# A change to a kernel

A Trainium2 kernel in raw Bass. Each change is traced through the code before it is run; then its result is given, and at the end why.

## The inputs

From the reference program:

~~~python
D_MODEL = 1024
BATCH = 1
SEQ = 256
DEPTH = 2
CTX_LEN = 256
GRID_W = 64
HEAD_DIM = 64
NA_WIDTH = D_MODEL // 2
NA_HEADS = NA_WIDTH // HEAD_DIM
NA_WIN_ROWS = 8
NA_WIN_COLS = 16
NA_QCB = 16
NA_KCB = 32
RW_WIDTH = D_MODEL // 4
RW_HEADS = RW_WIDTH // HEAD_DIM
RW_DECAY_RANK = 64
RW_A_RANK = 64
RW_GATE_RANK = 128
RW_LORA = RW_DECAY_RANK + RW_A_RANK + RW_GATE_RANK
RW_IN = 3 * RW_WIDTH + 2 * RW_LORA
RW_GN_EPS = 64e-5
CV_WIDTH = D_MODEL // 4
CV_CONV_LEN = 31
MIX_WIDTH = NA_WIDTH + RW_WIDTH + CV_WIDTH
IN_WIDTH = 3 * NA_WIDTH + RW_IN + 2 * CV_WIDTH
D_FF = 2816
N_EXPERTS = 8
TOP_K = 2
D_FF_EXPERT = 3584
MOE_BLOCK = 128
N_DENSE_LAYERS = (DEPTH + 1) // 2
N_MOE_LAYERS = DEPTH // 2
RMS_EPS = 1e-6
LN_EPS = 1e-5
D_MIX = D_MODEL
N_Q_HEADS = 8
N_KV_HEADS = 2
GQA_GROUP = N_Q_HEADS // N_KV_HEADS
ATTN_W = N_Q_HEADS * HEAD_DIM
KV_W = N_KV_HEADS * HEAD_DIM
N_SG_HEADS = 4
SG_W = N_SG_HEADS * HEAD_DIM
SG_CHUNK = 128
N_CONV_GROUPS = 4
CONV_K = 3
Q_BLOCK = 128
def setup_inputs(seed=0):
    out = dict(first_inputs(seed))
    for name, value in second_inputs(seed + 1).items():
        if name != "x":
            out[name + "_2"] = value
    return out
def setup_inputs(seed=0):
    import zlib
    import numpy as np
    out = dict(_drawn_inputs(seed))
    spreads = {}
    factors = {'norm1_g': 4.32,
     'na_rpb': 8.0,
     'rw_w2': 3.552,
     'rw_k_k': 3.847,
     'rw_k_a': 3.358,
     'rw_gn_g': 5.64,
     'rw_gn_b': 5.291,
     'cv_dw_b': 4.106,
     'cv_ln_g': 8.0,
     'cv_ln_b': 6.199,
     'norm1_g_2': 3.796,
     'q_norm_g_2': 86.993,
     'k_norm_g_2': 83.574,
     'sg_norm_g_2': 45.24,
     'norm2_g_2': 19.362,
     'norm2_g': 3.282,
     'sg_b_2': 4.489}
    for name, (base, spread) in spreads.items():
        noise = np.random.default_rng([zlib.crc32(name.encode()), seed]).standard_normal(out[name].shape)
        drawn = base * np.exp(spread * noise) if base else spread * noise
        out[name] = jnp.asarray(drawn.astype(out[name].dtype))
    for name, factor in factors.items():
        out[name] = (out[name] * factor).astype(out[name].dtype)
    return out
~~~

## The kernel

This version passes the check below. Parts that the changes do not touch are left out, as marked.

~~~python
from contextlib import ExitStack
import numpy as np
import concourse.bass as bass
from concourse import mybir
F32 = mybir.dt.float32
F32R = mybir.dt.float32r
ACT = mybir.ActivationFunctionType
ALU = mybir.AluOpType
AX = mybir.AxisListType
P = 128
D = 1024
KT = D // P
CTX, LAT = 256, 256
T = CTX + LAT
DH = 64
DEPTH = 2
NA_H, NA_W = 8, 512
RW_W, RW_IN = 256, 1280
CV_TAPS, CV_PAD = 31, 15
D_FF, D_FFE, N_EXP = 2816, 3584, 8
# ... lines 21 to 23 left out
RING = 6
CH = 64
NCH = T // CH
NEG = -1.0e30
FF_UNITS, FFE_UNITS = D_FF // UNIT, D_FFE // UNIT
# ... lines 29 to 47 left out
CON = {}
# ... lines 49 to 54 left out
    CON[_name] = (_at, _at + _n)
    _at += _n
CON_COLS = _at
EPS_RMS, EPS_LN, EPS_GN, EPS_KK = 0, 1, 2, 3
# ... lines 59 to 61 left out
        lo, hi = CON[name]
# ... lines 63 to 73 left out
    two = lambda f, b: [f, f, b, b]
# ... lines 75 to 81 left out
    axis, half, freq = f // 32, (f % 32) // 16, f % 16
    inv = (1.0 / (10000.0 ** (np.arange(16, dtype=np.float32) * np.float32(2.0) / np.float32(32)))).astype(np.float32)
    tok = np.arange(LAT)
# ... lines 85 to 96 left out
    lo, _ = CON["eps"]
    for at, v in ((EPS_RMS, 1e-6), (EPS_LN, 1e-5), (EPS_GN, 64e-5), (EPS_KK, 1e-12)):
# ... lines 99 to 110 left out
    def one(self, name):
        assert self.names[self.i] == name, (self.names[self.i], name)
        self.i += 1
        return self.s.one()
    def at(self, name):
        return self.s.at(self.names.index(name) + 1)
# ... lines 117 to 119 left out
    def one(self, times=1):
        self.m += times
        return 1
    def at(self, k):
        return max(self.n + k, 0) if isinstance(k, int) else k + self.n
def build(nc, parts, xt_in, ct_in, con_in, par1_in, par2_in, lora_in, gate2_in, router_in, bias_in,
          sgw_in, sgb_in, out):
    ctx = ExitStack()
    sb = lambda name, cols: ctx.enter_context(nc.sbuf_tensor(name, [P, cols], F32))
    sems = {}
    def S(name):
        if name not in sems:
            sems[name] = Signal(ctx.enter_context(nc.semaphore(name)))
        return sems[name]
# ... lines 134 to 137 left out
    con = sb("constants", CON_COLS)
# ... lines 139 to 146 left out
    banks = ctx.enter_context(nc.psum_tensor("banks", [P, 8 * 512], F32))
# ... lines 148 to 152 left out
    v3 = lambda a, n: a.rearrange("p (a b) -> p a b", a=n)
    xT, hT, mixT = (v3(b[:, :], KT) for b in (x_buf, h_buf, mix_buf))
    bank = lambda i: banks[:, i * 512:(i + 1) * 512]
    C = lambda name: con[:, CON[name][0]:CON[name][1]]
    Q1 = lambda l, name, i: par1[l][:, P1[name][0] + i:P1[name][0] + i + 1]
    Q2 = lambda l, name, i: par2[l][:, P2[name][0] + i:P2[name][0] + i + 1]
    eps = lambda i: con[:, CON["eps"][0] + i:CON["eps"][0] + i + 1]
# ... lines 160 to 163 left out
        def __init__(self, at=0, buf=None, size=ARENA):
            self.at, self.buf, self.size = at, buf or arena, size
        def take(self, cols, n=None):
            a = self.buf[:, self.at:self.at + cols]
            self.at += cols
            assert self.at <= self.size, self.at
            return v3(a, n) if n else a
        def take_split(self, cols, n=None):
# ... lines 172 to 174 left out
    block = ctx.enter_context(nc.Block())
    loaded = [S(f"part_loaded_{i}") for i in range(RING)]
    used = S("parts_used")
    stream = {"put": 0, "got": 0, "skew": 0, "ahead": 0}
# ... lines 179 to 187 left out
        def _(pe):
            meet(pe)
        @block.scalar
        def _(act):
            meet(act)
        @block.vector
        def _(dve):
            meet(dve)
        @block.gpsimd
        def _(pool):
            meet(pool)
# ... lines 199 to 202 left out
        for _ in range(count):
# ... lines 204 to 222 left out
    def split_high(act, high, n, m, i=None, times=1):
        goal, depth = 16 * (n // RING + 1), high.shape[1]
# ... lines 225 to 230 left out
    def split_low(dve, high, n, m, i=None, times=1):
        goal = m + 1 - stream["ahead"]
        dve.wait_ge(w_high.h, w_high.at(goal) if i is None else w_high.at(i * RING + goal))
        dve.tensor_tensor(low_slots[:, n % RING, :], slots[:, n % RING, :], high[:, m % high.shape[1], :].bitcast(F32),
                          ALU.subtract).then_inc(w_low.h, w_low.one(times))
    def take_split_part(pe, high, n, m, i=None):
        goal = m + 1 - stream["ahead"]
        pe.wait_ge(w_low.h, w_low.at(goal) if i is None else w_low.at(i * RING + goal))
        return high[:, m % high.shape[1], :], low_slots[:, n % RING, :]
    AHEAD = 2
    class Ahead:
        def __init__(self, high, taken, split_here, shared=False):
# ... lines 243 to 250 left out
        def split_low(self, dve):
            for j in range(AHEAD):
                n = self.first + j
                dve.wait_ge(w_high.h, w_high.at(self.here + j + 1))
                dve.tensor_tensor(low_slots[:, n % RING, :], slots[:, n % RING, :], self.high[:, j, :].bitcast(F32),
                                  ALU.subtract).then_inc(w_low.h, w_low.one())
    halves_of = {"h": (hT, v3(mix_split[:, :], KT), v3(h_split[:, :], KT)),
                 "mix": (mixT, v3(h_split[:, :], KT), v3(mix_split[:, :], KT))}
    t_high, t_low = S("tokens_high"), S("tokens_low")
# ... lines 260 to 269 left out
        def square(self, act, k, cols=None, last=True):
# ... lines 271 to 276 left out
        def sum(self, pe, k, before=0):
            pe.wait_ge(self.squared.h, self.squared.at(before + k + 1))
            mm = pe.matmul(bank(MEAN)[:, 0:self.hi - self.lo], C("mean_d"), self.sq[:, k, :], start=k == 0, stop=k == KT - 1)
            if k == KT - 1:
                mm.then_inc(self.mean.h, self.mean.one())
    class Normed:
        def __init__(self, stat, cols, gain, shift, nth=0):
# ... lines 284 to 324 left out
        def on_act(self, act):
            if not self.nth:
                self.take_root(act)
            for k in range(KT):
                self.high(act, k)
        def on_dve(self, dve):
            self.invert(dve)
            for k in range(KT + 1):
                if k < KT:
                    self.scale(dve, k, hT)
                if k:
                    self.low(dve, k - 1)
# ... lines 337 to 339 left out
        def on_act(self, act):
            plain, high, _ = halves_of[self.which]
            for k in range(KT):
                act.activation(high[:, k, self.cols[0]:self.cols[1]], plain[:, k, self.cols[0]:self.cols[1]], ACT.Copy)\
                    .then_inc(t_high.h, t_high.one())
        def on_dve(self, dve):
            plain, high, low = halves_of[self.which]
            for k in range(KT):
                dve.wait_ge(t_high.h, t_high.at(k + 1))
                dve.tensor_tensor(low[:, k, self.cols[0]:self.cols[1]], plain[:, k, self.cols[0]:self.cols[1]],
                                  high[:, k, self.cols[0]:self.cols[1]].bitcast(F32), ALU.subtract).then_inc(t_low.h, t_low.one())
# ... lines 351 to 354 left out
            self.n, self.first = len(self.tiles) // 2, stream["got"]
# ... lines 356 to 358 left out
        def turn(self, pe, m):
            for j in range(2):
                at = 256 + 2 * (4 * m + j)
                o = bank(7)[:, at:at + 8].rearrange("p (w s) -> p w s", w=2)[:, :, 0:2]
                mm = pe.matmul(o, self.rows[:, m % 2, j * P:(j + 1) * P], C("fold"), start=True, stop=True)
            return mm
# ... lines 365 to 410 left out
        ahead = Ahead(next_high, 0, 0)
        @block.sync
        def _(sp):
            load_parts(sp, mod.n)
        @block.tensor
        def _(pe):
            for _ in range(2 * mod.n):
                mod.half(pe)
            mod.last(pe)
            for k in range(KT):
                stat.sum(pe, k)
# ... lines 422 to 449 left out
    def project(tiles, tokens, which, high, after=None):
        ready, free = S("tile_ready"), {"act": S("tile_free_act"), "dve": S("tile_free_dve")}
        first = stream["got"]
        n_parts = tiles[-1]["part"] + 1
        closes = [t + 1 == len(tiles) or tiles[t + 1]["part"] != tiles[t]["part"] for t in range(len(tiles))]
        _, x_high, x_low = halves_of[which]
        depth, ahead = high.shape[1], stream["ahead"]
        @block.sync
        def _(sp):
            load_parts(sp, n_parts)
        @block.scalar
        def _(act):
            if not ahead:
                split_high(act, high, first, 0)
            tokens.on_act(act)
            for m in range(max(ahead, 1), depth):
                split_high(act, high, first + m, m)
        @block.vector
        def _(dve):
            if not ahead:
                split_low(dve, high, first, 0)
            tokens.on_dve(dve)
            for m in range(max(ahead, 1), depth):
                split_low(dve, high, first + m, m)
        def next_high(act, t):
            m = tiles[t]["part"] + depth
            if closes[t] and m < n_parts:
                split_high(act, high, first + m, m)
        def next_low(dve, t):
            m = tiles[t]["part"] + depth
            if closes[t] and m < n_parts:
                split_low(dve, high, first + m, m)
# ... lines 482 to 486 left out
                if "tok" in tile:
                    c = slice(tile["tok"] * P, (tile["tok"] + 1) * P)
# ... lines 489 to 491 left out
                    lo, hi = tile["cols"]
# ... lines 493 to 500 left out
            opening = [t for t in range(len(tiles)) if tiles[t]["part"] == 0]
# ... lines 502 to 508 left out
                if tiles[t]["part"] != part:
                    part = tiles[t]["part"]
                    wh, wl = (v3(w, KT) for w in take_split_part(pe, high, first + part, part))
                if t >= 8:
                    o = tiles[t - 8]["owner"]
# ... lines 514 to 520 left out
        def tile_done(t):
            if closes[t]:
                return used.h, first + tiles[t]["part"] + 1
            return ready.h, ready.at(sum(not c for c in closes[:t + 1]))
# ... lines 525 to 542 left out
    def attention(pairs, q, k, v, scale, k_tile, v_col, at):
        a = Arena(at)
        nk_max = max(len(u[3]) for u in pairs) * P
        pr = a.take(4 * nk_max).rearrange("p (r h k) -> p r h k", r=2, h=2)
        ptr = [v3(a.take(nk_max // P * LAT), nk_max // P) for _ in range(2)]
        st = a.take(2 * 6, 2)
        top = lambda i: st[:, i % 2, 0:2]
        below = lambda i: st[:, i % 2, 2:4]
        total = lambda i: st[:, i % 2, 4:6]
        s_ok, mm_ok, m_ok, e_ok, ri_ok, n_ok, t_ok, c_ok, o_ok, w_ok = (S(f"attn_{x}") for x in (
            "scores", "rowmax", "max", "exp", "inverse", "probs", "probs_turned", "turned_copied", "out", "out_copied"))
        N = len(pairs)
        halves = [slice(0, DH), slice(DH, 2 * DH)]
        score_bank = lambda i, h: bank(2 * (i % 2) + h)
        width = lambda i: len(pairs[i][3]) * P
        @block.tensor
        def _(pe):
# ... lines 560 to 582 left out
            def values(g):
                tile, _, _, vt, _, _ = pairs[2 * g]
# ... lines 585 to 601 left out
        def _(dve):
            def tops(i):
# ... lines 604 to 612 left out
            def normalise(i):
# ... lines 614 to 616 left out
                for h in range(2):
                    p_ = pr[:, i % 2, h, 0:width(i)]
                    dve.tensor_scalar(p_, p_, top(i)[:, h:h + 1], None, ALU.mult).then_inc(n_ok.h, n_ok.one())
            def copy_out(g):
                tile, _, _, _, _, oc = pairs[2 * g]
                dve.wait_ge(o_ok.h, o_ok.at(g + 1))
                dve.tensor_copy(mixT[:, tile, oc:oc + LAT], bank(6 + g % 2)[:, 0:LAT]).then_inc(w_ok.h, w_ok.one())
# ... lines 624 to 631 left out
        def _(act):
            def exp(i):
                act.wait_ge(m_ok.h, m_ok.at(i + 1))
                if i >= 2:
                    act.wait_ge(t_ok.h, t_ok.at(2 * (i - 1)))
                    act.wait_ge(n_ok.h, n_ok.at(2 * (i - 1)))
                for h in range(2):
                    act.activation(pr[:, i % 2, h, 0:width(i)], score_bank(i, h)[:, 0:width(i)], ACT.Exp,
                                   bias=below(i)[:, h:h + 1], scale=scale, accum_out=total(i)[:, h:h + 1])\
                        .then_inc(e_ok.h, e_ok.one())
            def copy_turned(i):
                g, j, nt = i // 2, i % 2, len(pairs[i][3])
                if g >= 1 and not j:
                    act.wait_ge(o_ok.h, o_ok.at(g))
                for h in range(2):
                    act.wait_ge(t_ok.h, t_ok.at(2 * i + h + 1))
                    act.activation(ptr[h][:, 0:nt, j * P:(j + 1) * P], v3(bank(4 + h)[:, 0:nt * P], nt), ACT.Copy)\
                        .then_inc(c_ok.h, c_ok.one())
            for i in range(N + 2):
                if i < N:
                    exp(i)
                if i >= 2:
# ... lines 654 to 660 stand in the diff
            if t == 3:
                pe.wait_ge(added.h, added.at(2))
            if t >= 3:
                stat.sum(pe, t - 3)
# ... lines 665 to 671 stand in the diff
        @block.scalar
        def _(act):
            stat.warm(act)
            for t in range(len(tiles)):
                next_high(act, t)
                act.wait_ge(added.h, added.at(t + 1))
                stat.square(act, t)
                if ahead and t == 3:
                    ahead.split_high(act)
        @block.vector
        def _(dve):
            for t in range(len(tiles)):
                dve.wait_ge(*tile_done(t))
                for s in range(2):
                    a, b = s * CTX, (s + 1) * CTX
                    if not lo <= a < hi:
                        continue
                    ps = bank(t % 8)[:, a - lo:b - lo]
                    ins = dve.tensor_tensor(xT[:, t, a:b], ps, xT[:, t, a:b], ALU.add)
                ins.then_inc(added.h, added.one())
                next_low(dve, t)
                if ahead and t == 3:
# ... lines 694 to 699 left out
    def feed_forward(kind, n_units, c0, residual, tokens, behind=None, stat=None, next_high=None, taps=None, last=False):
# ... lines 701 to 705 left out
        high = ff_high(kind)
        assert stream["ahead"] == AHEAD
        _, x_high, x_low = halves_of["h"]
        ahead = Ahead(next_high or high, 3 * n_units, 3 * n_units - AHEAD, next_high is None) if not last else None
# ... lines 710 to 712 left out
        N = n_units
        B = stream["got"]
# ... lines 715 to 733 left out
        def _(sp):
            load_parts(sp, 2)
            if trips:
                load_looped(sp, trips)
            load_parts(sp, 3 * (n_units - 2 * trips) - 2)
# ... lines 739 to 741 left out
        def _(pe):
            def terms(bk, wh, wl, j, k):
                for n, (w, x) in enumerate(((wh, x_high), (wh, x_low), (wl, x_high))):
                    mm = pe.matmul(bk[:, j * 256:(j + 1) * 256], w[:, k, j * P:(j + 1) * P],
                                   x[:, k, c0:c0 + 256], start=k == 0 and n == 0, stop=k == KT - 1 and n == 2)
                return mm
# ... lines 748 to 904 left out
    def recurrence(l, us, at, taps):
# ... lines 906 to 927 left out
        head_cols = C("head_sum").rearrange("p (h f) -> p h f", h=2)[:, :, 0]
        over_head = lambda a: a.broadcast_to((P, DH))
        hs = [slice(0, DH), slice(DH, 2 * DH)]
# ... lines 931 to 935 left out
        def _(sp):
            sp.dma_start(lora, lora_in[l, :, :].rearrange("p (d n) -> p d n", d=2)).then_inc(lo_in.h, 16)
            sp.dma_start(g2w, gate2_in[l, :, :].rearrange("p (d n) -> p d n", d=2)).then_inc(lo_in.h, 16)
        pairs = [f"{hp}{d}" for d in range(2) for hp in range(2)]
# ... lines 940 to 949 left out
        A_, V_, P_ = Steps(S("rw_act"), an), Steps(S("rw_dve"), vn), Steps(S("rw_pe"), pn)
        W = lambda d, hp: bank(4 * d + hp)
# ... lines 952 to 1049 left out
            dve.tensor_copy(back[:, :, :, 0], run[:, :, :, CH - 1]).then_inc(V_.h, V_.one("first"))
# ... lines 1051 to 1090 left out
        lo = v3(us[:, 6:10, :].rearrange("p a b -> p (a b)"), 4)
        take = lambda: gb.take(512, 8)
# ... lines 1093 to 1095 left out
        X = gb.take(512, 2)
# ... lines 1097 to 1139 left out
        P_, V_, A_ = Steps(S("rc_pe"), pn), Steps(S("rc_dve"), vn), Steps(S("rc_act"), an)
        hs = [slice(0, 64), slice(64, 128)]
# ... lines 1142 to 1147 left out
        for at in places:
# ... lines 1149 to 1161 left out
            def _(sp):
                load_parts(sp, mod.n)
# ... lines 1164 to 1525 left out
            dve.tensor_tensor(bon[:, :, c0:T], bon[:, :, c0:T], bonus[1][:, :, c0:T], ALU.add).then_inc(bnV.h, bnV.one("add"))
# ... lines 1527 to 1532 left out
        lo, hi = cols
        n, nb, n_parts = hi - lo, (hi - lo) // P, 4
        high = Arena(12320).take_split(3 * PART, 3)
        fb = Arena(5120)
        dv, sq = fb.take(4 * n, 4), fb.take(4 * n, 4)
        small = Arena(4096)
        gn_root, gn_inv = small.take(4 * 8, 4), small.take(4 * 8, 4)
        head_cols = C("head_sum").rearrange("p (h f) -> p h f", h=2)[:, :, 0]
        over_head = lambda a: a.broadcast_to((P, DH))
        hs = [slice(0, DH), slice(DH, 2 * DH)]
        _, x_high, x_low = halves_of["mix"]
        order, rows = (0, 2, 1, 3), (0, 1, 2, 3, 6, 7, 4, 5)
        first = stream["got"]
        ready, added, stat = S("tile_ready"), S("x_residual"), Squares(cols, 0)
        ahead = Ahead(next_high_buf, n_parts, n_parts) if next_high_buf is not None else None
        P_ = Steps(S("gn_pe"), [f"m{q}" for q in order] + ["v0", "v2", "e0", "v1", "e2", "v3", "e1", "e3"])
        A_ = Steps(S("gn_act"), ["s0", "s2", "r0", "s1", "r2", "s3", "r1", "r3"])
        V_ = Steps(S("gn_dve"), ["d0", "d2", "d1", "d3", "i0", "i2", "g0", "b0", "add0", "i1", "g2", "b2", "o0",
                                 "i3", "g1", "b1", "add1", "g3", "b3", "o1"])
        def tile_done(t):
            return (used.h, first + t // 2 + 1) if t % 2 else (ready.h, ready.at(t // 2 + 1))
        @block.sync
        def _(sp):
            load_parts(sp, n_parts)
# ... lines 1557 to 1740 left out
    def experts(l, normed):
# ... lines 1742 to 1744 left out
        at = a.at
        rt = a.take(KT * N_EXP, KT)
        W = lambda: a.take(2 * N_EXP, 2)
# ... lines 1748 to 1752 left out
        def _(act):
            act.dma_start(rt, router_in[:, :].rearrange("p (k e) -> p k e", e=N_EXP)).then_inc(rin.h, 16)
# ... lines 1755 to 1757 left out
        A_ = Steps(S("route_act"), ["t0", "e", "t1"])
# ... lines 1759 to 1928 left out
                def take(n, i):
                    pe.wait_ge(wl_ok.h, i * RING + (n + 1))
                    return high[:, n % 3, :], low_slots[:, n % RING, :]
# ... lines 1932 to 2102 left out
        def _(sp):
            sp.wait_ge(S("phase_met").h, 4 * phase["n"])
    mixer_high = Arena(16384).take_split(HIGHS * PART, HIGHS)
    def mixer_inputs(l, tokens):
# ... lines 2107 to 2112 left out
        bias = a.take(2 * NA_H * LAT, 2 * NA_H)
# ... lines 2114 to 2116 left out
        tiles = [dict(part=t // 2, j=t % 2, cols=(first, T), owner="act") for t in range(4)]
# ... lines 2118 to 2122 left out
        tile_done, free, next_high, next_low = project(tiles, tokens, "h", mixer_high)
# ... lines 2124 to 2126 left out
        def _(act):
            act.dma_start(bias, bias_in[l, :, :].rearrange("p (q k) -> p q k", k=LAT)).then_inc(b_in.h, 16)
            for t in range(len(tiles)):
                bk = bank(t % 8)
# ... lines 2131 to 2135 left out
                elif t < 16:
                    p, tok = divmod(t - 8, 4)
# ... lines 2138 to 2153 left out
        def _(dve):
# ... lines 2155 to 2161 left out
            for t in range(16, 26):
# ... lines 2163 to 2166 left out
                                                  ALU.mult, ALU.add).then_inc(side.h, side.one())
                dve.wait_ge(side.h, side.at(i + 1))
                dve.scalar_tensor_tensor(u3[:, :, 0:CTX - 1], p3[:, :, 1:CTX], Q1(l, "mu_next", i),
                                                         u3[:, :, 0:CTX - 1], ALU.mult, ALU.add).then_inc(free["dve"].h, free["dve"].one())
                next_low(dve, t)
            for t in range(28, 30):
                i = t - 28
                dve.wait_ge(*tile_done(t))
                dve.wait_ge(free["act"].h, free["act"].at(18))
                ns = (T - first) // CTX
                dve.tensor_tensor(glu[:, i, 2 - ns:2, CV_PAD:CV_PAD + CTX],
                                                  bank(t % 8)[:, 0:T - first].rearrange("p (s t) -> p s t", s=ns),
                                                  gate[:, i, first:T].rearrange("p (s t) -> p s t", s=ns), ALU.mult).then_inc(free["dve"].h, free["dve"].one())
        end_phase()
        stream["ahead"] = 0
        pairs = [(tile, CTX + t * P, [(CTX, T), (0, CTX)], [2, 3, 0, 1],
                  [bias[:, t * NA_H + 2 * tile + h, :] for h in range(2)], CTX) for tile in range(NA_H // 2) for t in range(2)]
        if ctx_out:
            pairs += [(tile, t * P, [(0, CTX)], [0, 1], None, 0) for tile in range(NA_H // 2) for t in range(2)]
        taps = Taps(l, glu, 0 if ctx_out else 1)
        attention(pairs, q, k, v, 1.0, lambda tile: tile, lambda tile, half: tile * P + half * DH, at)
        return recurrence(l, us, 10 * T, taps)
# ... lines 2189 to 2322 stand in the diff
        act.dma_start(ct[:, :], ct_in[:, :]).then_inc(ready.h, 16)
        act.dma_start(con[:, :], con_in[:, :]).then_inc(ready.h, 16)
        for l in range(DEPTH):
            act.dma_start(par1[l][:, :], par1_in[l, :, :]).then_inc(ready.h, 16)
        act.dma_start(x_buf[:, :], xt_in[:, :]).then_inc(late.h, 16)
        for l in range(DEPTH):
            act.dma_start(par2[l][:, :], par2_in[l, :, :]).then_inc(late.h, 16)
        act.wait_ge(ready.h, 16 * 4)
        act.activation(ct[:, :], ct[:, :], ACT.Silu).then_inc(S("condition").h, S("condition").one())
    end_phase()
    def gated(l_gate, s):
        def put(dve, m, acc):
            cols = xT[:, m, s * CTX:(s + 1) * CTX]
            if l_gate:
                ins = dve.scalar_tensor_tensor(cols, acc, modc(l_gate - 1, 40 + m, s), cols, ALU.mult, ALU.add)
            else:
                ins = dve.tensor_tensor(cols, acc, cols, ALU.add)
            return ins
        return put
    def final_norm(next_high):
        stat, after = Squares(lat, 0), Squares(lat, 2048)
        normed = Normed(stat, lat, lambda k, s: Q1(0, "final_g", k), None)
        ahead = Ahead(next_high, 0, 0)
# ... lines 2346 to 2357 left out
        def _(pe):
            for k in range(KT):
                stat.sum(pe, k)
            pe.wait_ge(normed.rooted.h, normed.rooted.at(1))
            for k in range(KT):
                after.sum(pe, k, KT)
        @block.vector
        def _(dve):
            normed.invert(dve)
            for k in range(KT):
                normed.scale(dve, k, xT)
            ahead.split_low(dve)
# ... lines 2370 to 2372 left out
    lat = (CTX, T)
    stat = Squares((0, T), 0)
    modulation([(0, 0, 16)], late, stat, mixer_high)
    for l in range(DEPTH):
        ctx_out = l < DEPTH - 1
        cols = (0, T) if ctx_out else (CTX, T)
        sums = mixer_inputs(l, Normed(stat, (0, T), gain1(l), lambda t, s, l=l: modc(l, t, s)))
# ... lines 2380 to 2393 left out
    for l in range(DEPTH):
# ... lines 2395 to 2398 left out
        feed_forward("conv", FF_UNITS, CTX, gated(False, 1), normed, stat=stat, next_high=second_high if stat else None,
                     taps=lambda tap, t, l=l: Q2(l, "ffn_w", 44 * tap + t), last=stat is None)
    @block.scalar
    def _(act):
        stored = S("output_stored")
        act.dma_start(out[:, :].rearrange("p (k t) -> p k t", k=KT), xT[:, :, CTX:T]).then_inc(stored.h, 16)
        act.wait_ge(stored.h, 16)
# ... lines 2406 to 2497 left out
~~~

## The check

Each version is built for the chip and then run in the instruction-level simulator with its race detector on. The run must end, and the outputs must be finite and agree with the reference within bounds. A version can fail by a data race, a semaphore race, a deadlock, NaN or inf, wrong values, a read of memory that it has not written, or a refusal by the build. The simulator fills memory that was never written with NaN and refuses most reads of bytes that still belong to an earlier tile.

## Change 1, to the kernel above

~~~diff
--- before.py
+++ after.py
@@ -654,7 +654,8 @@
                     copy_turned(i - 2)
         end_phase()
     def out_project(cols, next_high_buf, n_parts=4):
-        tiles = [dict(part=p, j=j, cols=cols, owner="dve") for p in range(n_parts) for j in range(2)]
+        here = (0, cols[1] - cols[0])
+        tiles = [dict(part=p, j=j, cols=here, owner="dve") for p in range(n_parts) for j in range(2)]
         stat = Squares(cols, 0)
         added = S("x_residual")
         def after(pe, t):
@@ -665,7 +666,7 @@
             if t == len(tiles) - 1:
                 for k in range(t - 2, KT):
                     stat.sum(pe, k)
-        tile_done, free, next_high, next_low = project(tiles, Plain("mix", cols), "mix",
+        tile_done, free, next_high, next_low = project(tiles, Plain("mix", here), "mix",
                                                        Arena(12288).take_split(3 * PART, 3), after)
         lo, hi = cols
         ahead = Ahead(next_high_buf, 0, n_parts) if next_high_buf is not None else None
@@ -2189,134 +2190,338 @@
     second_high = Arena(12288).take_split(3 * PART, 3)
     def second_mixers(l, tokens):
         a = Arena()
-        qk = a.take(5 * LAT, 5)
-        v = a.take(2 * P, 2)
+        qk, v = a.take(5 * LAT, 5), a.take(2 * P, 2)
         sv, su, cb, cc = (a.take(2 * LAT, 2) for _ in range(4))
         cx = a.take(2 * (LAT + 2), 2)
-        qn, sq, sd = a.take(5 * LAT, 5), a.take(7 * LAT, 7), a.take(6 * LAT, 6)
+        qn, sq, sd, sn = a.take(5 * LAT, 5), a.take(7 * LAT, 7), a.take(LAT), a.take(2 * LAT, 2)
         vnt, sgw, sgb, cv = a.take(2 * 2 * P, 2), a.take(4 * P, 4), a.take(P), a.take(2 * LAT, 2)
-        at = a.at
-        lat = (CTX, T)
-        tiles = [dict(part=t // 2, j=t % 2, cols=lat, owner="act") for t in range(4)]
-        tiles += [dict(part=2, j=0, cols=lat, owner="act")]
-        tiles += [dict(part=2, tok=2 + t, cols=lat, owner="act") for t in range(2)]
-        tiles += [dict(part=3 + t // 2, j=t % 2, cols=lat, owner="act") for t in range(8)]
-        tiles += [dict(part=7, j=t, cols=lat, owner="dve") for t in range(2)]
-        tile_done, free, next_high, next_low = project(tiles, tokens, "h", second_high)
-        assert at <= 12288
-        s_in = S("gating_loaded")
+        root_of, inv_of = a.take(20, 10), a.take(20, 10)
+        pr = a.take(4 * LAT).rearrange("p (r h k) -> p r h k", r=2, h=2)
+        ptr = a.take(4 * LAT).rearrange("p (h t k) -> p h t k", h=2, t=2)
+        st = a.take(2 * 6, 2)
+        top, below, total = (lambda i: st[:, i % 2, 0:2]), (lambda i: st[:, i % 2, 2:4]), (lambda i: st[:, i % 2, 4:6])
+        assert a.at <= 12288
+        lo, hi = CTX, T
+        high, ahead, depth = second_high, stream["ahead"], 3
+        first, n_parts, n_tiles = stream["got"], 8, 17
+        _, x_high, x_low = halves_of["h"]
+        part_of = [0, 0, 1, 1, 2, 2, 2] + [3 + t // 2 for t in range(10)]
+        closes = [t == n_tiles - 1 or part_of[t + 1] != part_of[t] for t in range(n_tiles)]
+        tile_bank = lambda t: bank(6 + t % 2)
+        ready, copied, crossed = S("tile_ready"), S("m2_copied"), S("m2_crossed")
+        s_in, pad = S("gating_loaded"), S("conv_pad")
+        head_cols = C("head_sum").rearrange("p (h f) -> p h f", h=2)[:, :, 0]
+        hs = [slice(0, DH), slice(DH, 2 * DH)]
+        squared, summed, rooted, inverse, spread = (S(f"m2_{x}") for x in ("squared", "summed", "rooted", "inverse", "spread"))
+        normal, swapped, turning, g_mean, g_root, g_inv, g_norm, g_turned, g_copied, g_mixed, g_out, taps, c_out = (
+            S(f"m2_{x}") for x in ("normal", "swapped", "rotation", "g_mean", "g_root", "g_inv", "g_norm", "g_turned", "g_copied",
+                                   "g_mixed", "g_out", "taps", "c_out"))
+        s_ok, mm_ok, m_ok, e_ok, ri_ok, n_ok, t_ok, c_ok, o_ok, w_ok = (S(f"attn_{x}") for x in (
+            "scores", "rowmax", "max", "exp", "inverse", "probs", "probs_turned", "turned_copied", "out", "out_copied"))
+        N = 8
+        score_bank = lambda i, h: bank(2 * ((i + 1) % 2) + h)
+        two = lambda x: x.rearrange("p (o t) -> p o t", o=1).broadcast_to((P, 2, LAT))
+        couple = lambda x, i: x[:, 2 * i:2 * i + 2, :]
+        def tile_done(t):
+            if closes[t]:
+                return used.h, first + part_of[t] + 1
+            return ready.h, ready.at(sum(not c for c in closes[:t + 1]))
+        @block.sync
+        def _(sp):
+            load_parts(sp, n_parts)
+        @block.tensor
+        def _(pe):
+            weights = {}
+            def terms(t, k):
+                p = part_of[t]
+                if p not in weights:
+                    weights[p] = [v3(w, KT) for w in take_split_part(pe, high, first + p, p)]
+                wh, wl = weights[p]
+                o = tile_bank(t)[:, 0:LAT]
+                if t in (5, 6):
+                    c = slice((t - 3) * P, (t - 2) * P)
+                    pairs = [(x[:, k, c], w[:, k, :]) for x, w in ((x_high, wh), (x_high, wl), (x_low, wh))]
+                else:
+                    j = t % 2 if t < 5 else (t + 1) % 2
+                    c = slice(j * P, (j + 1) * P)
+                    pairs = [(w[:, k, c], x[:, k, lo:hi]) for w, x in ((wh, x_high), (wh, x_low), (wl, x_high))]
+                for n, (left, right) in enumerate(pairs):
+                    mm = pe.matmul(o, left, right, start=k == 0 and n == 0, stop=k == KT - 1 and n == 2)
+                if k == KT - 1:
+                    done = used if closes[t] else ready
+                    mm.then_inc(done.h, done.one())
+            def tile(t):
+                pe.wait_ge(copied.h, copied.at(t - 1))
+                for k in range(KT):
+                    terms(t, k)
+            def sums():
+                pe.wait_ge(squared.h, squared.at(5))
+                for t in range(5):
+                    for b in range(2):
+                        i = 2 * t + b
+                        mm = pe.matmul(bank(4)[:, 2 * i:2 * i + 2], sq[:, t, b * P:(b + 1) * P], head_cols, start=True, stop=True)
+                mm.then_inc(summed.h, summed.one())
+            def spread_out():
+                pe.wait_ge(inverse.h, inverse.at(1))
+                for t in (4, 0, 1, 2, 3):
+                    o = bank(2)[:, 0:LAT] if t == 4 else bank(t // 2)[:, (t % 2) * LAT:(t % 2 + 1) * LAT]
+                    for b in range(2):
+                        for j, h in enumerate(hs):
+                            one = inv_of[:, 2 * t + b, j:j + 1].broadcast_to((P, DH))
+                            mm = pe.matmul(o[h, b * P:(b + 1) * P], one, C("ident"), start=True, stop=True)
+                    if t in (4, 1, 3):
+                        mm.then_inc(spread.h, spread.one())
+            def swap(i):
+                pe.wait_ge(normal.h, normal.at(i + 1))
+                if i == 0:
+                    mm = pe.matmul(bank(3)[:, 0:LAT], C("swap"), qn[:, 4, :], start=True, stop=True)
+                else:
+                    for t in (2 * i - 2, 2 * i - 1):
+                        mm = pe.matmul(bank(i - 1)[:, (t % 2) * LAT:(t % 2 + 1) * LAT], C("swap"), qn[:, t, :], start=True, stop=True)
+                mm.then_inc(swapped.h, swapped.one())
+            def gate_mean():
+                pe.wait_ge(squared.h, squared.at(7))
+                for i in range(2):
+                    mm = pe.matmul(bank(5)[:, 0:LAT], C("mean_cv"), sq[:, 5 + i, :], start=i == 0, stop=i == 1)
+                mm.then_inc(g_mean.h, g_mean.one())
+            def gate_turn():
+                pe.wait_ge(g_norm.h, g_norm.at(2))
+                for c in range(2):
+                    for i in range(2):
+                        mm = pe.transpose(bank(5)[:, c * 256 + i * P:c * 256 + (i + 1) * P], sn[:, i, c * P:(c + 1) * P],
+                                          C("ident"))
+                mm.then_inc(g_turned.h, g_turned.one())
+            def gate_mix():
+                pe.wait_ge(g_copied.h, g_copied.at(1))
+                pe.wait_ge(s_in.h, 32 * (l + 1))
+                for h in range(4):
+                    for c in range(2):
+                        o = bank(5)[hs[h % 2], (h // 2) * LAT + c * P:(h // 2) * LAT + (c + 1) * P]
+                        pe.matmul(o, vnt[:, c, h * DH:(h + 1) * DH], sgw[:, h, :], start=True, stop=False)
+                        at = CON["sel"][0] + h * P
+                        mm = pe.matmul(o, con[0:4, at:at + DH], sgb[0:4, :], start=False, stop=True)
+                mm.then_inc(g_mixed.h, g_mixed.one())
+            def scores(i):
+                j, t = divmod(i, 2)
+                pe.wait_ge(turning.h, turning.at(9 if i else 6))
+                if i >= 2:
+                    pe.wait_ge(e_ok.h, e_ok.at(2 * (i - 1)))
+                for h, part in enumerate(hs):
+                    mm = pe.matmul(score_bank(i, h)[:, 0:LAT], qk[part, j, t * P:(t + 1) * P], qk[part, 4, :], start=True, stop=True)
+                mm.then_inc(s_ok.h, s_ok.one())
+            def turn(i):
+                pe.wait_ge(n_ok.h, n_ok.at(2 * (i + 1)))
+                if i:
+                    pe.wait_ge(c_ok.h, c_ok.at(i))
+                for h in range(2):
+                    for t in range(2):
+                        mm = pe.transpose(bank(4)[:, h * LAT + t * P:h * LAT + (t + 1) * P], pr[:, i % 2, h, t * P:(t + 1) * P],
+                                          C("ident"))
+                mm.then_inc(t_ok.h, t_ok.one())
+            def values(g):
+                pe.wait_ge(c_ok.h, c_ok.at(2 * (g + 1)))
+                if g:
+                    pe.wait_ge(w_ok.h, w_ok.at(g))
+                else:
+                    pe.wait_ge(g_out.h, g_out.at(2))
+                for t in range(2):
+                    for h, part in enumerate(hs):
+                        mm = pe.matmul(bank(5)[part, 0:LAT], v[:, t, h * DH:(h + 1) * DH], ptr[:, h, t, :], start=t == 0, stop=t == 1)
+                mm.then_inc(o_ok.h, o_ok.one())
+            for k in range(KT):
+                pe.wait_ge(t_low.h, t_low.at(k + 1))
+                for t in range(2):
+                    terms(t, k)
+            for t in range(2, 7):
+                tile(t)
+            sums()
+            tile(7)
+            spread_out()
+            tile(8)
+            swap(0)
+            swap(1)
+            tile(9)
+            gate_mean()
+            swap(2)
+            tile(10)
+            for i in range(N + 3):
+                if i < N:
+                    scores(i)
+                if i == 0:
+                    gate_turn()
+                if i == 1:
+                    gate_mix()
+                if i >= 3 and (i - 3) % 2:
+                    values((i - 3) // 2)
+                if 2 <= i <= N + 1:
+                    turn(i - 2)
+                if 11 + i < n_tiles:
+                    tile(11 + i)
+        stream["got"] += n_parts
         @block.scalar
         def _(act):
+            tokens.on_act(act)
+            for m in range(max(ahead, 1), depth):
+                split_high(act, high, first + m, m)
             act.dma_start(sgw, sgw_in[l, :, :].rearrange("p (h n) -> p h n", h=4)).then_inc(s_in.h, 16)
             act.dma_start(sgb[0:4, :], sgb_in[l, :, :]).then_inc(s_in.h, 16)
-            for t in range(15):
+            def tile_out(t):
                 act.wait_ge(*tile_done(t))
-                bk = bank(t % 8)
+                b = tile_bank(t)
+                if t < 5:
+                    act.activation(sq[:, t, :], b[:, 0:LAT], ACT.Square).then_inc(squared.h, squared.one())
+                if t in (7, 8):
+                    act.activation(sq[:, t - 2, :], b[:, 0:LAT], ACT.Square).then_inc(squared.h, squared.one())
                 if t < 5:
                     o = qk[:, t, :]
                 elif t < 7:
                     o = v[:, t - 5, :]
                 else:
                     o = (sv, su, cb, cc)[(t - 7) // 2][:, (t - 7) % 2, :]
-                at_ = P if 5 <= t < 7 else 0
-                act.activation(o, bk[:, at_:LAT], ACT.Copy).then_inc(free["act"].h, free["act"].one())
-                next_high(act, t)
+                act.activation(o, b[:, P if t in (5, 6) else 0:LAT], ACT.Copy).then_inc(copied.h, copied.one())
+                m = part_of[t] + depth
+                if closes[t] and m < n_parts:
+                    split_high(act, high, first + m, m)
+            def exp(i):
+                act.wait_ge(m_ok.h, m_ok.at(i + 1))
+                if i >= 2:
+                    act.wait_ge(t_ok.h, t_ok.at(i - 1))
+                for h in range(2):
+                    act.activation(pr[:, i % 2, h, :], score_bank(i, h)[:, 0:LAT], ACT.Exp, bias=below(i)[:, h:h + 1],
+                                   scale=DH ** -0.5, accum_out=total(i)[:, h:h + 1]).then_inc(e_ok.h, e_ok.one())
+            def copy_turned(i):
+                g, j = divmod(i, 2)
+                if g and not j:
+                    act.wait_ge(o_ok.h, o_ok.at(g))
+                act.wait_ge(t_ok.h, t_ok.at(i + 1))
+                act.activation(ptr[:, :, :, j * P:(j + 1) * P], bank(4).rearrange("p (h t k) -> p h t k", h=2, t=2), ACT.Copy)\
+                    .then_inc(c_ok.h, c_ok.one())
+            for t in range(7):
+                tile_out(t)
+            act.wait_ge(summed.h, summed.at(1))
+            act.activation(root_of, v3(bank(4)[:, 0:20], 10), ACT.Sqrt, bias=eps(EPS_RMS), scale=1.0 / DH)\
+                .then_inc(rooted.h, rooted.one())
+            for t in range(7, 10):
+                tile_out(t)
+            act.wait_ge(g_mean.h, g_mean.at(1))
+            act.activation(sd, bank(5)[:, 0:LAT], ACT.Sqrt, bias=eps(EPS_RMS)).then_inc(g_root.h, g_root.one())
+            tile_out(10)
+            for i in range(N + 2):
+                if i < N:
+                    exp(i)
+                if i == 0:
+                    act.wait_ge(g_turned.h, g_turned.at(1))
+                    act.activation(vnt.rearrange("p c n -> p (c n)"), bank(5), ACT.Copy).then_inc(g_copied.h, g_copied.one())
+                if i >= 2:
+                    copy_turned(i - 2)
+                if 11 + i < 15:
+                    tile_out(11 + i)
         @block.vector
         def _(dve):
-            pad = S("conv_pad")
+            tokens.on_dve(dve)
+            for m in range(max(ahead, 1), depth):
+                split_low(dve, high, first + m, m)
             dve.memset(cx[:, :, 0:1], 0.0).then_inc(pad.h, pad.one())
             dve.memset(cx[:, :, LAT + 1:LAT + 2], 0.0).then_inc(pad.h, pad.one())
-            for t in range(15):
-                next_low(dve, t)
+            def next_low(t):
+                m = part_of[t] + depth
+                if closes[t] and m < n_parts:
+                    split_low(dve, high, first + m, m)
+            def norm(i):
+                dve.wait_ge(spread.h, spread.at(i + 1))
+                if i == 0:
+                    dve.scalar_tensor_tensor(qn[:, 4, :], qk[:, 4, :], Q2(l, "k_g", 0), bank(2)[:, 0:LAT], ALU.mult, ALU.mult)\
+                        .then_inc(normal.h, normal.one())
+                else:
+                    dve.scalar_tensor_tensor(couple(qn, i - 1), couple(qk, i - 1), Q2(l, "q_g", 0), v3(bank(i - 1), 2),
+                                             ALU.mult, ALU.mult).then_inc(normal.h, normal.one())
+            def rotate(i):
+                dve.wait_ge(swapped.h, swapped.at(i + 1))
+                dve.wait_ge(normal.h, normal.at(i + 1))
+                if i == 0:
+                    x, n, sw, sin, cos = qk[:, 4, :], qn[:, 4, :], bank(3)[:, 0:LAT], C("sin"), C("cos")
+                else:
+                    x, n, sw, sin, cos = couple(qk, i - 1), couple(qn, i - 1), v3(bank(i - 1), 2), two(C("sin")), two(C("cos"))
+                dve.tensor_tensor(x, sw, sin, ALU.mult).then_inc(turning.h, turning.one())
+                dve.tensor_tensor(n, n, cos, ALU.mult).then_inc(turning.h, turning.one())
+                dve.wait_ge(turning.h, turning.at(3 * i + 2))
+                dve.tensor_tensor(x, x, n, ALU.add).then_inc(turning.h, turning.one())
+            def tops(i):
+                dve.wait_ge(s_ok.h, s_ok.at(i + 1))
+                if i >= 2:
+                    dve.wait_ge(e_ok.h, e_ok.at(2 * (i - 1)))
+                    dve.wait_ge(n_ok.h, n_ok.at(2 * (i - 1)))
+                for h in range(2):
+                    dve.tensor_reduce(top(i)[:, h:h + 1], score_bank(i, h)[:, 0:LAT], AX.X, ALU.max).then_inc(mm_ok.h, mm_ok.one())
+                dve.wait_ge(mm_ok.h, mm_ok.at(2 * (i + 1)))
+                dve.tensor_scalar(below(i), top(i), -DH ** -0.5, None, ALU.mult).then_inc(m_ok.h, m_ok.one())
+            def normalise(i):
+                dve.wait_ge(e_ok.h, e_ok.at(2 * (i + 1)))
+                dve.reciprocal(top(i), total(i)).then_inc(ri_ok.h, ri_ok.one())
+                dve.wait_ge(ri_ok.h, ri_ok.at(i + 1))
+                for h in range(2):
+                    p_ = pr[:, i % 2, h, :]
+                    dve.tensor_scalar(p_, p_, top(i)[:, h:h + 1], None, ALU.mult).then_inc(n_ok.h, n_ok.one())
+            def copy_out(g):
+                dve.wait_ge(o_ok.h, o_ok.at(g + 1))
+                dve.tensor_copy(mixT[:, g, 0:CTX], bank(5)[:, 0:LAT]).then_inc(w_ok.h, w_ok.one())
+            for t in range(7):
+                next_low(t)
+            dve.wait_ge(rooted.h, rooted.at(1))
+            dve.reciprocal(inv_of, root_of).then_inc(inverse.h, inverse.one())
+            for i in range(3):
+                norm(i)
+            next_low(8)
+            rotate(0)
+            rotate(1)
+            rotate(2)
+            dve.wait_ge(g_root.h, g_root.at(1))
+            dve.reciprocal(sd, sd).then_inc(g_inv.h, g_inv.one())
+            dve.wait_ge(g_inv.h, g_inv.at(1))
+            dve.wait_ge(copied.h, copied.at(9))
             for i in range(2):
-                dve.wait_ge(*tile_done(15 + i))
-                dve.wait_ge(free["act"].h, free["act"].at(15))
-                dve.tensor_tensor(cx[:, i, 1:LAT + 1], bank((15 + i) % 8)[:, 0:LAT], cc[:, i, :], ALU.mult).then_inc(free["dve"].h, free["dve"].one())
+                dve.scalar_tensor_tensor(sn[:, i, :], sv[:, i, :], Q2(l, "sg_g", i), sd, ALU.mult, ALU.mult)\
+                    .then_inc(g_norm.h, g_norm.one())
+            next_low(10)
+            for i in range(N + 5):
+                if i < N:
+                    tops(i)
+                if 1 <= i <= N:
+                    normalise(i - 1)
+                if i == 2:
+                    dve.wait_ge(g_mixed.h, g_mixed.at(1))
+                    dve.wait_ge(copied.h, copied.at(11))
+                    for j in range(2):
+                        dve.tensor_tensor(mixT[:, 4 + j, 0:CTX], bank(5)[:, j * LAT:(j + 1) * LAT], su[:, j, :], ALU.mult)\
+                            .then_inc(g_out.h, g_out.one())
+                if i >= 5 and i % 2 and (i - 5) // 2 < N // 2:
+                    copy_out((i - 5) // 2)
+                if 11 + i < 15:
+                    next_low(11 + i)
+                if 6 <= i <= 7:
+                    j = i - 6
+                    dve.wait_ge(*tile_done(15 + j))
+                    dve.wait_ge(copied.h, copied.at(15))
+                    dve.tensor_tensor(cx[:, j, 1:LAT + 1], tile_bank(15 + j)[:, 0:LAT], cc[:, j, :], ALU.mult)\
+                        .then_inc(crossed.h, crossed.one())
+                if 8 <= i <= 10:
+                    tap = i - 8
+                    dve.wait_ge(crossed.h, crossed.at(2))
+                    dve.wait_ge(pad.h, pad.m)
+                    if tap:
+                        dve.wait_ge(taps.h, taps.at(2 * tap))
+                    for j in range(2):
+                        w, x = Q2(l, "conv_w", 2 * tap + j), cx[:, j, tap:tap + LAT]
+                        ins = dve.tensor_scalar(cv[:, j, :], x, w, None, ALU.mult) if tap == 0 else \
+                            dve.scalar_tensor_tensor(cv[:, j, :], x, w, cv[:, j, :], ALU.mult, ALU.add)
+                        ins.then_inc(taps.h, taps.one())
+                if i == 11:
+                    dve.wait_ge(taps.h, taps.at(6))
+                    dve.wait_ge(copied.h, copied.at(13))
+                    for j in range(2):
+                        dve.tensor_tensor(mixT[:, 6 + j, 0:CTX], cv[:, j, :], cb[:, j, :], ALU.mult).then_inc(c_out.h, c_out.one())
         end_phase()
         stream["ahead"] = 0
-        sA, sP, sV = S("m2_act"), S("m2_pe"), S("m2_dve")
-        A_ = Steps(sA, [f"sq{t}" for t in range(7)] + [f"rt{t}" for t in range(6)] + ["tn0", "tn1"])
-        P_ = Steps(sP, [f"ms{t}" for t in range(6)] + [f"sw{t}" for t in range(5)] + ["vt", "mixed"])
-        V_ = Steps(sV, ["c00", "c01", "c10", "c11", "c20", "c21", "cm0", "cm1"] + [f"i{t}" for t in range(6)] +
-                   [f"n{t}" for t in range(7)] + [f"{x}{t}" for t in range(5) for x in ("sin", "cos", "rot")] + ["g0", "g1"])
-        bk = lambda t: bank(t)[:, 0:LAT]
-        @block.scalar
-        def _(act):
-            for t in range(7):
-                act.activation(sq[:, t, :], qk[:, t, :] if t < 5 else sv[:, t - 5, :], ACT.Square).then_inc(A_.h, A_.one(f"sq{t}"))
-            for t in range(6):
-                act.wait_ge(P_.h, P_.at(f"ms{t}"))
-                act.activation(sd[:, t, :], bk(t), ACT.Sqrt, bias=eps(EPS_RMS),
-                                                 scale=1.0 / DH if t < 5 else 1.0).then_inc(A_.h, A_.one(f"rt{t}"))
-            act.wait_ge(P_.h, P_.at("vt"))
-            for c in range(2):
-                act.activation(vnt[:, c, :], bank(6)[:, c * 256:(c + 1) * 256], ACT.Copy).then_inc(A_.h, A_.one(f"tn{c}"))
-        @block.tensor
-        def _(pe):
-            for t in range(5):
-                pe.wait_ge(A_.h, A_.at(f"sq{t}"))
-                pe.matmul(bk(t), C("head_sum"), sq[:, t, :], start=True, stop=True).then_inc(P_.h, P_.one(f"ms{t}"))
-            pe.wait_ge(A_.h, A_.at("sq6"))
-            for i in range(2):
-                mm = pe.matmul(bk(5), C("mean_cv"), sq[:, 5 + i, :], start=i == 0, stop=i == 1)
-            mm.then_inc(P_.h, P_.one("ms5"))
-            for t in range(5):
-                pe.wait_ge(V_.h, V_.at(f"n{t}"))
-                pe.matmul(bk(t), C("swap"), qn[:, t, :],
-                                            start=True, stop=True).then_inc(P_.h, P_.one(f"sw{t}"))
-            pe.wait_ge(V_.h, V_.at("n6"))
-            for c in range(2):
-                for i in range(2):
-                    mm = pe.transpose(bank(6)[:, c * 256 + i * P:c * 256 + (i + 1) * P], sq[:, 5 + i, c * P:(c + 1) * P],
-                                      C("ident"))
-            mm.then_inc(P_.h, P_.one("vt"))
-            pe.wait_ge(A_.h, A_.at("tn1"))
-            pe.wait_ge(s_in.h, 32 * (l + 1))
-            for h in range(4):
-                hs = slice((h % 2) * DH, (h % 2) * DH + DH)
-                for c in range(2):
-                    o = bank(7)[hs, (h // 2) * LAT + c * P:(h // 2) * LAT + (c + 1) * P]
-                    pe.matmul(o, vnt[:, c, h * DH:(h + 1) * DH], sgw[:, h, :], start=True, stop=False)
-                    lo = CON["sel"][0] + h * P
-                    mm = pe.matmul(o, con[0:4, lo:lo + DH], sgb[0:4, :], start=False, stop=True)
-            mm.then_inc(P_.h, P_.one("mixed"))
-        @block.vector
-        def _(dve):
-            for tap in range(3):
-                dve.wait_ge(sV.h, sV.m)
-                for i in range(2):
-                    w, x = Q2(l, "conv_w", 2 * tap + i), cx[:, i, tap:tap + LAT]
-                    ins = dve.tensor_scalar(cv[:, i, :], x, w, None, ALU.mult) if tap == 0 else \
-                        dve.scalar_tensor_tensor(cv[:, i, :], x, w, cv[:, i, :], ALU.mult, ALU.add)
-                    ins.then_inc(V_.h, V_.one(f"c{tap}{i}"))
-            dve.wait_ge(sV.h, sV.m)
-            for i in range(2):
-                dve.tensor_tensor(mixT[:, 6 + i, CTX:T], cv[:, i, :], cb[:, i, :], ALU.mult).then_inc(V_.h, V_.one(f"cm{i}"))
-            for t in range(6):
-                dve.wait_ge(A_.h, A_.at(f"rt{t}"))
-                dve.reciprocal(sd[:, t, :], sd[:, t, :]).then_inc(V_.h, V_.one(f"i{t}"))
-            dve.wait_ge(sV.h, sV.m)
-            for t in range(5):
-                dve.scalar_tensor_tensor(qn[:, t, :], qk[:, t, :], Q2(l, "q_g" if t < 4 else "k_g", 0),
-                                                          sd[:, t, :], ALU.mult, ALU.mult).then_inc(V_.h, V_.one(f"n{t}"))
-            dve.wait_ge(P_.h, P_.at("ms5"))
-            for i in range(2):
-                dve.scalar_tensor_tensor(sq[:, 5 + i, :], sv[:, i, :], Q2(l, "sg_g", i), sd[:, 5, :],
-                                                              ALU.mult, ALU.mult).then_inc(V_.h, V_.one(f"n{5 + i}"))
-            for t in range(5):
-                dve.wait_ge(P_.h, P_.at(f"sw{t}"))
-                dve.tensor_tensor(qk[:, t, :], bk(t), C("sin"),
-                                                     ALU.mult).then_inc(V_.h, V_.one(f"sin{t}"))
-                dve.tensor_tensor(qn[:, t, :], qn[:, t, :], C("cos"), ALU.mult).then_inc(V_.h, V_.one(f"cos{t}"))
-                dve.wait_ge(sV.h, sV.m)
-                dve.tensor_tensor(qk[:, t, :], qk[:, t, :], qn[:, t, :], ALU.add).then_inc(V_.h, V_.one(f"rot{t}"))
-            dve.wait_ge(P_.h, P_.at("mixed"))
-            for i in range(2):
-                dve.tensor_tensor(mixT[:, 4 + i, CTX:T], bank(7)[:, i * LAT:(i + 1) * LAT], su[:, i, :],
-                                                   ALU.mult).then_inc(V_.h, V_.one(f"g{i}"))
-        end_phase()
-        pairs = [(j, t * P, [(0, LAT)], [0, 1], None, CTX) for j in range(4) for t in range(2)]
-        attention(pairs, qk, qk, v, DH ** -0.5, lambda tile: 4, lambda tile, half: half * DH, at)
     ready, late = S("inputs_loaded"), S("tokens_loaded")
     @block.scalar
     def _(act):
~~~

### Trace

1. The diff in order.
 - `out_project`: `here = (0, cols[1] - cols[0])` replaces `cols` in the tile list and in `Plain`. For `cols = (256, 512)` this is token columns 0:256 of the mix halves.
 - `second_mixers` layout: `sd` shrinks. `sn`, `root_of`, `inv_of`, `pr`, `ptr` and `st` join the arena.
 - `project(...)` is inlined. Its 17 tiles go to banks 6 and 7, counted by `copied`.
 - Norm, rotation, gating, convolution and an inlined attention now share that phase, on banks 0 to 5, with `m2_*` and `attn_*` semaphores.
 - `mixT` is written at 0:CTX instead of CTX:T. The second phase and the `attention` call go.

2. Space. `qk` 1280, `v` 256, four pairs 2048 and `cx` 516 give 4100. Adding `qn` 1280, `sq` 1792, `sd` 256 and `sn` 512 gives 7940. `vnt` 512, `sgw` 512, `sgb` 128 and `cv` 512 give 9604. Roots 40, `pr` 1024, `ptr` 1024 and `st` 12 give 11704 columns, 46816 bytes of the 49152 below 12288. The assert holds.

3. Does the shift of `mixT` lose data? `mixT[:, g, 0:CTX]`, `4 + j` and `6 + j` cover k = 0..7 on columns 0:256, and `Plain("mix", here)` reads exactly these. In `after`, `bank(t % 8)[:, a - lo:b - lo]` with `lo = 256` reads 0:256. The projections read `x_high[:, k, lo:hi]` on 256:512, so even an alias of `mix_split` with `mix_buf` gives disjoint columns. Consistent.

4. Weight parts. `closes` is true at t = 1, 3, 6, 8, 10, 12, 14, 16. With depth 3, ACT splits parts 3, 4, 5, 6, 7 at 1, 3, 6, 8, 10. DVE calls `next_low` for 0..6, then 8, then 10: the same five. With `ahead` 2, both do part 2 first. ACT waits on `used` in `tile_out` before overwriting a high slot, and DVE's low follows `w_high`. Columns for t ≥ 7 use `(t + 1) % 2`: tile 7 gives 0 and tile 16 gives 1, matching the old list. Tiles 5 and 6 take token slices 2 and 3.

5. Tile banks. `tile(t)` waits `copied.at(t - 1)`: tile 2 needs 1, tile 9 needs 8, tile 16 needs 15. Each names the copy of tile t-2. `Square` precedes `Copy` on ACT, whose queue the Trainium skill calls strict FIFO. DVE reads tiles 15 and 16 in banks 7 and 6; no tile follows. Does `tile_done(15)` count rightly? Open tiles 0, 2, 4, 5, 7, 9, 11, 13, 15 are nine increments; correct.

6. Head norm. `sums` waits five squares and writes twenty columns of bank 4: token rows, two heads. ACT roots with `1.0 / DH`, and DVE inverts. `spread_out` multiplies a broadcast inverse by the identity, so row f, column n receives the inverse for token n. Incs follow tiles 4, 1, 3, matching `norm(0)` on bank 2, `norm(1)` on bank 0 and `norm(2)` on bank 1. Each DVE instruction has at most one PSUM tensor input, as the Trainium skill's PSUM page requires.

7. Rotation. `swap(i)` waits `normal.at(i + 1)` and overwrites bank 3, 0 or 1 after its reader has finished. `rotate` waits `swapped`, writes two products and waits `turning.at(3 * i + 2)`: 2, 5, 8. The total is 9. `scores(0)` waits 6, enough for k and q tiles 0 and 1; later scores wait 9. Bank 2 was last read by `norm(0)`, bank 3 by `rotate(0)`; both precede 6.

8. Bank 5 chain: `gate_mean`, root read by ACT, `g_inv`, `g_norm`, `gate_turn`, ACT copy to `vnt`, `gate_mix`, DVE product with `g_out`, then `values(0)` waiting `g_out.at(2)`. Later `values(g)` wait `w_ok.at(g)`. In `values`, both heads' groups are open together, but on partitions 0:64 and 64:128. The skill's PSUM page clears written bits per bank and quadrant, so the second start leaves the first sum intact.

9. Attention slots. `scores(2)` waits e_ok 2 for banks 2 and 3. `exp(2)` waits t_ok 1, and `turn(0)` had waited n_ok 2, so `pr` and `total` are free. `tops(2)` waits e_ok 2 and n_ok 2 for `st`. `turn(i)` waits c_ok i for bank 4. `copy_turned(2)` waits o_ok 1 for `ptr`; trip 3 follows it on ACT.

10. Deadlock? Before the loop, PE tile 9 precedes `swap(2)`; it needs part 4 and copied 8, both given before DVE blocks in `rotate(2)`. DVE's `next_low(8)` needs only ACT's tile 8, which follows `spread_out` on PE and needs nothing later of DVE. Loop trip 0: ACT `exp(0)` then g_turned, whose g_norm DVE issued before its loop. PE trip 3: `turn(1)` needs c_ok 1, after `exp(2)`, fed by scores 2 and turn 0. PE trip 4: `values(0)` needs c_ok 2, from ACT trip 3, whose `exp(3)` needs turn 1; g_out comes from DVE trip 2.

11. Middle and end. PE trip 6: `values(1)` needs w_ok 1 from DVE trip 5, which needs o_ok 1 from PE trip 4. PE trip 8: `values(2)` needs c_ok 6, after `exp(7)`, fed by `scores(7)`, and w_ok 2 from DVE trip 7. `values(3)` is at trip 10, `turn(7)` at 9, `copy_out(3)` at DVE trip 11 of 13. No cycle appears.

12. Convolution. Pads are waited through `pad.m`; `crossed` reaches 2 before the taps; taps wait 2, 4 and 6. `cb` needs copied 13 and `cc` copied 15, as waited. The `sgw` and `sgb` loads are both covered by 32 * (l + 1).

13. Unseen: where `MEAN` lies and the full semaphore count. The printed order puts the tile writes after `t_low`, which follows the root and its inverse, and about twenty new names against the 256 on the core, of which some are reserved, is no visible excess.

14. No fault follows from the printed lines. The riskiest new access is `mixT[:, g, 0:CTX]` while projections still stream the mix half; the column split `lo:hi` closes it. The forecast is a pass, with residual risk in the hidden helpers.

Verdict before the run: it passes the check (chance of passing: 83 in 100).

### Result

The version passed the check. It also gave the right result on a Trainium2 chip.

## Why change 1 passed

A near version failed with a data race:

~~~text
PsumBankConflict: PSUM bank conflict (core 0): PE WRITE(banks) and the earlier DVE READ(banks) both use PSUM bank 1, partitions 0-31, and nothing orders them: the earlier instruction is DVE instruction #1729 and engine PE is only synchronized with DVE instructions through #1728.
Prior Instruction I-18401 : DVE TensorTensor wait:S[m2_normal]>=3 out=[dt.float32@arena_set+512:[[22680, 128], [1, 512]]] in=[dt.float32@banks_set+512:[[4096, 128], [1, 512]], dt.float32@constants_set+2624:[[4052, 128], [0, 2], [1, 256]]] op=AluOpType.mult  update:S[m2_rotation]++1
[cut]
~~~

From that version to this one:

~~~diff
--- before.py
+++ after.py
@@ -2220,5 +2220,5 @@
             "scores", "rowmax", "max", "exp", "inverse", "probs", "probs_turned", "turned_copied", "out", "out_copied"))
         N = 8
-        score_bank = lambda i, h: bank(2 * (i % 2) + h)
+        score_bank = lambda i, h: bank(2 * ((i + 1) % 2) + h)
         two = lambda x: x.rearrange("p (o t) -> p o t", o=1).broadcast_to((P, 2, LAT))
         couple = lambda x, i: x[:, 2 * i:2 * i + 2, :]
@@ -2304,5 +2304,5 @@
             def scores(i):
                 j, t = divmod(i, 2)
-                pe.wait_ge(turning.h, turning.at(3 * (j // 2 + 2)))
+                pe.wait_ge(turning.h, turning.at(9 if i else 6))
                 if i >= 2:
                     pe.wait_ge(e_ok.h, e_ok.at(2 * (i - 1)))
~~~

The place most likely to break is the reuse of PSUM banks 0 to 3, from the rotation to the first scores. `rotate(0)` reads bank 3, `rotate(1)` bank 0 and `rotate(2)` bank 1, each adding three to `turning`; `norm(0)` reads bank 2.

Here `score_bank = lambda i, h: bank(2 * ((i + 1) % 2) + h)` sends pair 0 to banks 2 and 3, whose readers are finished at 6. Pair 1 goes to banks 0 and 1 and waits for 9 under `turning.at(9 if i else 6)`.

In the near version `2 * (i % 2) + h` gave pair 0 banks 0 and 1, while `3 * (j // 2 + 2)` is 6 for it. The product of `rotate(2)` with `sin`, DVE #1729, reads bank 1 and raises `turning` to 7. PE was ordered only through #1728, likely the add that makes 6. Hence `PsumBankConflict` on bank 1.

The first hunk is the cure for pair 0; with the new banks and the old wait, pair 1 would wait only for 6 on `turning`, but `gate_turn`, which PE runs before it, waits for `g_norm`, raised by DVE after `rotate(2)` (not run). The rule is in the message, and the Trainium skill's PSUM page states it for the chip: two engines may not use one bank and quadrant unordered.

The trace in hindsight. The forecast was right. Step 7 decided it: banks 2 and 3 are free at 6 and later scores wait for 9. It did not say that 9 protects bank 1, which `rotate(2)` reads, for pair 1.

Step 1, "counted by `copied`": `copied` counts tiles 0 to 14 only; DVE reads tiles 15 and 16 itself and raises `crossed`.

Step 3, "In `after`": the line `ps = bank(t % 8)[:, a - lo:b - lo]` stands in the vector block of `out_project`, and `after(pe, t)` holds only PE's waits and sums; the columns that step 3 gives are right.

Step 7, "overwrites bank 3, 0 or 1 after its reader": `norm(0)` reads bank 2, so bank 3 has no norm reader.

Step 9, "trip 3 follows it on ACT": `copy_turned(2)` runs in ACT trip 4 and `copy_turned(3)` in trip 5.

Step 14 calls `mixT[:, g, 0:CTX]` the riskiest access; the near run shows that it was the score banks.

Step 13 rested on left-out lines (`MEAN`, the body of `Normed`, the semaphore count); the passing run settles those doubts for the check. The other counts hold.

To carry over. When a phase reuses PSUM banks between stages, list for each first write the last read of every bank it touches, and check that the awaited count includes that read, not only the operands' writes.
